# A change to a kernel

A Trainium2 kernel in Tile. Each change is traced through the code before it is run; then its result is given, and at the end why.

## The inputs

From the reference program:

~~~python
D_MODEL = 1024
BATCH = 1
SEQ = 512
DEPTH = 2
N_A_LAYERS = DEPTH // 2
N_B_LAYERS = DEPTH - N_A_LAYERS
N_HEADS = 16
HEAD_DIM = 64
N_KV_GROUPS = 4
HEADS_PER_GROUP = N_HEADS // N_KV_GROUPS
D_FF = 4 * D_MODEL
CONV_WIDTH = 3
CMP_BLOCK = 32
CMP_STRIDE = 16
SEL_BLOCK = 64
SEL_TOP_N = 16
WINDOW = 512
PHI_HIDDEN = 256
N_BUCKETS = 32
MAX_DISTANCE = 128
Q_BLOCK = 128
EPS = 1e-6
NEG_INF = -1e30
FORCED_SCORE = 1e9
kernel_name = "yoco_shortconv_nsa_hybrid"
_drawn_inputs = setup_inputs
def setup_inputs(seed: int = 0) -> dict:
    key = jax.random.key(seed)
    ks = jax.random.split(key, 22)
    f32 = jnp.float32
    D, H, G, dh = D_MODEL, N_HEADS, N_KV_GROUPS, HEAD_DIM
    def nrm(k, shape, scale):
        return jax.random.normal(k, shape, f32) * scale
    return {
        "x": nrm(ks[0], (BATCH, SEQ, D), 1.0),
        "rel_bias": nrm(ks[1], (N_BUCKETS, H), 0.5),
        "norm_mix": 1.0 + nrm(ks[2], (DEPTH, D), 0.1),
        "norm_mlp": 1.0 + nrm(ks[3], (DEPTH, D), 0.1),
        "mlp_w1": nrm(ks[4], (DEPTH, D, D_FF), D ** -0.5),
        "mlp_w2": nrm(ks[5], (DEPTH, D_FF, D), 0.5 * D_FF ** -0.5),
        "a_w_in": nrm(ks[6], (N_A_LAYERS, D, 3 * D), D ** -0.5),
        "a_conv_w": nrm(ks[7], (N_A_LAYERS, CONV_WIDTH, D), CONV_WIDTH ** -0.5),
        "a_w_out": nrm(ks[8], (N_A_LAYERS, D, D), D ** -0.5),
        "kv_norm": 1.0 + nrm(ks[9], (D,), 0.1),
        "w_kv": nrm(ks[10], (D, 6 * G * dh), D ** -0.5),
        "cmp_pe_k": nrm(ks[11], (CMP_BLOCK, dh), 0.1),
        "cmp_pe_v": nrm(ks[12], (CMP_BLOCK, dh), 0.1),
        "phi_k_w1": nrm(ks[13], (CMP_BLOCK * dh, PHI_HIDDEN), (CMP_BLOCK * dh) ** -0.5),
        "phi_k_w2": nrm(ks[14], (PHI_HIDDEN, dh), PHI_HIDDEN ** -0.5),
        "phi_v_w1": nrm(ks[15], (CMP_BLOCK * dh, PHI_HIDDEN), (CMP_BLOCK * dh) ** -0.5),
        "phi_v_w2": nrm(ks[16], (PHI_HIDDEN, dh), PHI_HIDDEN ** -0.5),
        "b_w_qg": nrm(ks[17], (N_B_LAYERS, D, H * dh + 3 * H), D ** -0.5),
        "b_w_o": nrm(ks[18], (N_B_LAYERS, H * dh, D), (H * dh) ** -0.5),
        "final_norm": 1.0 + nrm(ks[19], (D,), 0.1),
    }
def setup_inputs(seed=0):
    import zlib
    import numpy as np
    out = dict(_drawn_inputs(seed))
    spreads = {}
    factors = {'kv_norm': 3.348, 'cmp_pe_k': 8.0, 'cmp_pe_v': 3.63}
    for name, (base, spread) in spreads.items():
        noise = np.random.default_rng([zlib.crc32(name.encode()), seed]).standard_normal(out[name].shape)
        drawn = base * np.exp(spread * noise) if base else spread * noise
        out[name] = __import__('jax').numpy.asarray(drawn.astype(out[name].dtype))
    for name, factor in factors.items():
        out[name] = (out[name] * factor).astype(out[name].dtype)
    return out
~~~

## The kernel

This version passes the check below. Parts that the changes do not touch are left out, as marked.

~~~python
import math
from contextlib import ExitStack
import numpy as np
import concourse.bass as bass
import concourse.tile as tile
from concourse import mybir
from concourse._compat import with_exitstack
F32 = mybir.dt.float32
F16 = mybir.dt.float16
AF = mybir.ActivationFunctionType
OP = mybir.AluOpType
PSUM = bass.MemoryType.PSUM
DRAM = bass.MemoryType.DRAM
S, D, F, H, G, DH = 512, 1024, 4096, 16, 4, 64
EPS = 1e-6
SW = 256.0
SW2 = 1024.0
SX = 4.0
SY = 16.0
SR = 16.0
SQ = 64.0
SK = 4.0
SP = 1024.0
SV = 16.0
SO = 16.0
SL = SQ * SK
NEG = -1e30 * SL
PAD = 143
EXT = PAD + S
TW = 528
def onehot_buckets():
    dist = np.arange(S).astype(np.int32)
    logd = np.log(np.maximum(dist, 1).astype(np.float32) / np.float32(16))
    large = 16 + (logd / np.float32(math.log(128 / 16)) * np.float32(16)).astype(np.int32)
    b = np.where(dist < 16, dist, np.minimum(large, 31))
    return (np.arange(32)[:, None] == b[None, :]).astype(np.float32)
@with_exitstack
def body(ctx, tc, x, rel_bias, norm_mix, norm_mlp, mlp_w1, mlp_w2, a_w_in, a_conv_w, a_w_out,
         kv_norm, w_kv, cmp_pe_k, cmp_pe_v, phi_k_w1, phi_k_w2, phi_v_w1, phi_v_w2,
         b_w_qg, b_w_o, final_norm, ident_c, onehot_c, out):
    nc = tc.nc
    PE, ACT, DVE, POOL = nc.tensor, nc.scalar, nc.vector, nc.gpsimd
    pool = lambda name, **k: tc.tile_pool(name=name, bufs=1, **k)
# ... lines 44 to 46 left out
    psum = ctx.enter_context(pool("psum", space=PSUM))
    dram = ctx.enter_context(pool("dram", space=DRAM))
    turn = [0]
    def bank(tag, shape=(128, 512)):
        n = {"a": 2, "b": 2, "c": 2, "d": 1, "e": 1}[tag]
        return psum.tile(list(shape), F32, name=tag, bufs=n)
    def acc():
        turn[0] += 1
        return bank("aabbcc"[turn[0] % 6])
    pieces = []
    def cols(w, c0, n, scale, k0=0, kn=8):
        pieces.append((w[k0 * 128:(k0 + kn) * 128, c0:c0 + n].rearrange("(c p) n -> p c n", p=128),
                       (kn, n), scale))
    def up_pair(w, m):
        v = w.rearrange("(c p) (j m n) -> p c j m n", p=128, j=2, n=128)
        for k in (0, 4):
            pieces.append((v[:, k:k + 4, :, m, :], (4, 256), SW))
    def down_blocks(w, p, half):
        v = w.rearrange("(j c p) n -> c p j n", j=2, p=128)
        for c in range(8 * half, 8 * half + 8, 2):
            pieces.append(([v[c + k, :, :, p * 256:(p + 1) * 256] for k in range(2)], None, SW2))
    def mlp_pieces(layer):
        for half in range(2):
            for p in range(8 * half, 8 * half + 8):
                up_pair(mlp_w1[layer], p)
            for p in range(4):
                down_blocks(mlp_w2[layer], p, half)
    def block(w, c0, scale=SW, k0=0, kn=8):
        for k in range(k0, k0 + kn, 4):
            cols(w, c0, 256, scale, k, 4)
# ... lines 77 to 79 left out
    for p in range(1, 4):
        for part in (1, 2, 0):
            block(a_w_in[0], part * D + p * 256)
    for p in range(4):
        block(a_w_out[0], p * 256)
    mlp_pieces(0)
    block(w_kv, 512)
    block(b_w_qg[0], 0)
    cols(b_w_qg[0], 1024, 48, SW)
    block(w_kv, 768)
    block(b_w_qg[0], 256)
    block(w_kv, 1024)
    block(w_kv, 1280)
    block(b_w_qg[0], 512)
    block(w_kv, 0)
    block(phi_k_w1, 0, SW, 0, 16)
    cols(phi_k_w2, 0, 64, SW, 0, 2)
    block(w_kv, 256)
    block(phi_v_w1, 0, SW, 0, 16)
    cols(phi_v_w2, 0, 64, SW, 0, 2)
    block(b_w_qg[0], 768)
    for g in range(0, 4, 2):
        for p in range(4):
            cols(b_w_o[0], p * 256, 256, SW, 2 * g, 4)
    mlp_pieces(1)
    NS, NW, AHEAD, PIECE = 3, 4, 2, 1024
    NS2, NW2, AHEAD2, PIECE2 = 3, 4, 3, 2048
    W_SUMS = ((OP.add, 4, 0, 2), (OP.subtract, 5, 4, 1), (OP.subtract, 6, 1, 0), (OP.subtract, 7, 3, 5))
    R_SUMS = ((OP.subtract, 4, 0, 1), (OP.subtract, 5, 2, 4), (OP.subtract, 6, 2, 0), (OP.subtract, 7, 3, 5))
    PRODUCTS = ((1, 1), (3, 3), (5, 5), (6, 6), (4, 4), (7, 2), (2, 7))
    staged, ready = {}, {}
    pos = {"dma": 0, "cv": 0, "use": 0}
    def blocked(i):
        return pieces[i][1] is None
    def load_piece():
        i = pos["dma"]
        if i >= len(pieces):
            return
        src, shape, _ = pieces[i]
        if shape is None:
            t = wk[0].tile([128, PIECE2], F32, name="wst2", bufs=NS2)
            for k, u in enumerate(src):
                nc.sync.dma_start(t[:, k * PIECE:k * PIECE + 512].rearrange("p (j n) -> p j n", j=2), u)
        else:
            t = wpool.tile([128, PIECE], F32, name="wst", bufs=NS)
            a, n = shape
            v = t[:, :a * n].rearrange("p (a n) -> p a n", a=a)
            if len(src.shape) == 4:
                v = v.rearrange("p a (j n) -> p a j n", j=2)
                for j in range(2):
                    nc.sync.dma_start(v[:, :, j], src[:, :, j])
            else:
                nc.sync.dma_start(v, src)
        staged[i] = t
        pos["dma"] += 1
    def convert_piece(step=1024):
        i = pos["cv"]
        if i >= len(pieces):
            return
        _, shape, sc = pieces[i]
        t = staged.pop(i)
        pos["cv"] += 1
        if shape is None:
# ... lines 143 to 145 left out
            hi, lo = (wk[0].tile([128, 2, 7, 128], F16, name=n, bufs=NW2) for n in ("whi2", "wlo2"))
# ... lines 147 to 150 left out
        else:
            a, n = shape
            hi = wpool.tile([128, PIECE], F16, name="whi", bufs=NW)
            lo = wpool.tile([128, PIECE], F16, name="wlo", bufs=NW)
            for s in range(0, a * n, step):
                e = min(s + step, a * n)
                w = t[:, s:e]
                ACT.activation(hi[:, s:e], w, AF.Copy, scale=sc)
                DVE.scalar_tensor_tensor(lo[:, s:e], w, sc, hi[:, s:e], op0=OP.mult, op1=OP.subtract)
                yield
            r = lambda w: w[:, :a * n].rearrange("p (a n) -> p a n", a=a)
            ready[i] = (r(hi), r(lo))
        while pos["dma"] < len(pieces):
# ... lines 164 to 167 left out
    def next_piece():
        i = pos["use"]
        pos["use"] += 1
        while i not in ready:
            for _ in convert_piece():
                pass
        return ready.pop(i)
    def ahead():
        while pos["cv"] < len(pieces) and pos["cv"] < pos["use"] + (AHEAD2 if blocked(pos["cv"]) else AHEAD):
            yield from convert_piece()
    def drain(gen):
        for _ in gen:
            pass
    first = tc.tile_pool(name="first", bufs=1)
    wk = [first.__enter__()]
    ones = const.tile([128, 1], F32, name="ones")
    DVE.memset(ones, 1.0)
    zero = const.tile([128, 1], F32, name="zero")
    DVE.memset(zero, 0.0)
    eps = const.tile([128, 1], F32, name="eps")
    DVE.memset(eps, EPS)
    idle = wk[0].tile([128, S], F16, name="idle")
    DVE.memset(idle, 0.0)
    def keep_busy(n):
        for _ in range(n):
            PE.matmul(bank("c"), idle[:, 0:128], idle, start=True, stop=True)
    keep_busy(7)
    warm = const.tile([128, 1], F32, name="warm")
    ACT.activation(warm, ones, AF.Square)
    ident = const.tile([128, 128], F32, name="ident")
    nc.sync.dma_start(ident, ident_c)
    vec_in = wk[0].tile([64, 128], F32, name="vec_in")
# ... lines 200 to 204 left out
    xt4 = wk[0].tile([128, 4, D], F32, name="xt")
    xt = [xt4[:, t] for t in range(4)]
    x4 = x[0].rearrange("(t p) d -> p t d", p=128)
    def load_x(c0, c1):
        hs = slice(c0 * 128, c1 * 128)
        nc.sync.dma_start(xt4[:, :, hs], x4[:, :, hs])
# ... lines 211 to 217 left out
    onehot = wk[0].tile([32, S], F32, name="onehot")
    nc.gpsimd.dma_start(onehot, onehot_c)
    relb = wk[0].tile([32, H], F32, name="relb")
    nc.gpsimd.dma_start(relb, rel_bias)
    pe_in = wk[0].tile([16, 2, 128], F32, name="pe_in")
    nc.gpsimd.dma_start(pe_in[:, 0], cmp_pe_k.rearrange("(c r) d -> c (r d)", r=2))
    nc.gpsimd.dma_start(pe_in[:, 1], cmp_pe_v.rearrange("(c r) d -> c (r d)", r=2))
    X = const.tile([128, 8, S], F32, name="X")
    vec = const.tile([128, 64], F32, name="vec")
# ... lines 227 to 231 left out
    def new_split(p, name, bufs=1):
        return tuple(p.tile([128, 8, S], F16, name=name + e, bufs=bufs) for e in "hl")
    def split_gain(dst, c, src, gname):
        g = vec[:, gain[gname] + c:gain[gname] + c + 1]
        hi = ACT.activation(dst[0][:, c], src, AF.Copy, scale=g)
        DVE.scalar_tensor_tensor(dst[1][:, c], src, g, dst[0][:, c], op0=OP.mult, op1=OP.subtract)
        return hi
    def rstd_of(ss):
        n = ss.shape[1]
        r = work.tile([128, n], F32, name="rs_r", bufs=2)
        ACT.activation(r, ss, AF.Sqrt, bias=eps, scale=1.0 / D)
        a = work.tile([128, n], F32, name="rs_a", bufs=2)
        DVE.tensor_scalar(a, ss, -0.5 / D, -0.5 * EPS, op0=OP.mult, op1=OP.add)
        DVE.reciprocal(r, r)
        t = work.tile([128, n], F32, name="rs_t", bufs=2)
        DVE.tensor_tensor(t, r, r, op=OP.mult)
        DVE.tensor_tensor(t, t, a, op=OP.mult)
        DVE.scalar_tensor_tensor(r, t, 1.5, r, op0=OP.add, op1=OP.mult)
        return r
    def broadcast_rows(r):
        p = bank("e")
        for t in range(4):
            PE.transpose(p[:, t * 128:(t + 1) * 128], r[:, t:t + 1].to_broadcast([128, 128]), ident)
        return p
    def row_tile(p, scale):
        t = work.tile([128, S], F32, name="rb", bufs=3)
        ACT.activation(t, p, AF.Copy, scale=scale)
        return t
    class SumSq:
        def __init__(self):
            self.acc = work.tile([128, S], F32, name="ssacc", bufs=1)
            self.n = 0
        def add(self, src):
            if self.n == 0:
                ACT.activation(self.acc, src, AF.Square)
            else:
                q = work.tile([128, S], F32, name="sq", bufs=1)
                ACT.activation(q, src, AF.Square)
                DVE.tensor_tensor(self.acc, self.acc, q, op=OP.add)
            self.n += 1
        def rstd(self):
            p = bank("d")
            for t in range(4):
                PE.matmul(p[:, t:t + 1], self.acc[:, t * 128:(t + 1) * 128], ones, start=True, stop=True)
            self.r = rstd_of(p[:, 0:4])
    def mm3(ps, w, xs, start, stop):
        PE.matmul(ps, w[0], xs[0], start=start, stop=False)
        PE.matmul(ps, w[0], xs[1], start=False, stop=False)
        PE.matmul(ps, w[1], xs[0], start=False, stop=stop)
    def pair(xs, ps, kn=8, mid=None):
        for c in range(kn):
            if c % 4 == 0:
                if c:
                    drain(ahead())
                w = next_piece()
            if c == 5 and mid:
                mid()
            for m in range(2):
                mm3(ps[m], [u[:, c % 4, m * 128:(m + 1) * 128] for u in w], [u[:, c] for u in xs],
                    c == 0, c == kn - 1)
    def ftile(name, bufs=2, n=S):
        return wk[0].tile([128, n], F32, name=name, bufs=bufs)
    def split_to(hi, lo, src, scale=1.0):
        ACT.activation(hi, src, AF.Copy, scale=scale)
        if scale == 1.0:
            DVE.tensor_tensor(lo, src, hi, op=OP.subtract)
        else:
            DVE.scalar_tensor_tensor(lo, src, scale, hi, op0=OP.mult, op1=OP.subtract)
    xs = new_split(wk[0], "x0")
    def x_chunk(c):
        p = bank("de"[c % 2])
        for t in range(4):
            last = PE.transpose(p[:, t * 128:(t + 1) * 128], xt[t][:, c * 128:(c + 1) * 128], ident)
        if c == 0:
            with tc.issue_after(last.ins):
                keep_busy(5)
        hi = split_gain(xs, c, p, "mix0")
        DVE.tensor_copy(X[:, c], p)
        return hi
    def x_rstd():
        ss0 = work.tile([128, 4], F32, name="ss0")
        for t in range(4):
            junk = wk[0].tile([128, D], F32, name="junk", bufs=1)
            ACT.activation(junk, xt[t], AF.Square, accum_out=ss0[:, t:t + 1])
        return rstd_of(ss0)
    ys = new_split(wk[0], "y")
    for p in range(4):
# ... lines 319 to 322 left out
            def first_pairs(dst, w, c):
                part = 1 if dst is pc else 2 if dst is pu else 0
                for m in range(2):
                    mm3(dst[m], [u[:, part, m * 128:(m + 1) * 128] for u in w], [u[:, c] for u in xs],
                        c == 0, c == 7)
# ... lines 328 to 344 left out
        if p == 1:
            ext = wk[0].tile([H, EXT], F32, name="ext")
# ... lines 347 to 350 left out
            ext_d = dram.tile([H, EXT], F32, name="ext_d")
            nc.scalar.dma_start(ext_d, ext)
            pet = const.tile([128, 2, 16], F32, name="pet")
# ... lines 354 to 390 left out
    def residual_in(ps, ch, scale):
        DVE.scalar_tensor_tensor(X[:, ch], ps, scale, X[:, ch], op0=OP.mult, op1=OP.add)
# ... lines 393 to 406 left out
    def mlp_up(xs, ss, rh, half, rb):
        turn[0] = 1
        for p in range(8):
# ... lines 410 to 416 left out
            t = wk[0].tile([128, 2, S], F32, name="ml_t", bufs=1)
            for m in range(2):
                DVE.scalar_tensor_tensor(t[:, m], ph[m], 0.0, rb, op0=OP.max, op1=OP.mult)
            z = wk[0].tile([128, 8, 256], F32, name="ml_z", bufs=2)
# ... lines 421 to 426 left out
    def combine(p, acc7, done):
# ... lines 428 to 431 left out
        both = X[:, 2 * p:2 * p + 2, n2]
        def stt(o, ps, y):
            DVE.scalar_tensor_tensor(o, ps, sc, y, op0=OP.mult, op1=OP.add)
        p1 = wk[0].tile([128, 256], F32, name="dn_p", bufs=1)
        ACT.activation(p1, P1, AF.Copy, scale=sc)
        wv = wk[0].tile([128, 2, 256], F32, name="dn_w", bufs=1)
# ... lines 438 to 440 left out
        E = DVE
# ... lines 442 to 446 left out
        E.tensor_tensor(both, both, wv, op=OP.add)
# ... lines 448 to 450 left out
        if done:
            yield from done(p)
    def mlp_down(rh, done, mid=None, last=None):
        post = iter(())
        for p in range(4):
            bk = [bank(g) for g in ("aabb" if p % 2 == 0 else "ccde")]
            acc7 = [bk[i // 2][:, (i % 2) * 256:(i % 2) * 256 + 256] for i in range(7)]
            def product(i, c, w):
                a, b = PRODUCTS[i]
                wh, wl = (u[:, a - 1] for u in w)
                xh, xl = (u[:, c, b - 1] for u in rh)
                other = i % 2 == 1
                PE.matmul(acc7[i], wh, xh, start=c == 0 and not other, stop=False, skip_group_check=other)
                PE.matmul(acc7[i], wh, xl, start=False, stop=False, skip_group_check=other)
                PE.matmul(acc7[i], wl, xh, start=False, stop=c == 7, skip_group_check=other)
# ... lines 466 to 486 left out
    def first_half(hp, xs, ss):
        rh = tuple(hp.tile([128, 8, 7, 256], F16, name=n) for n in ("rh", "rl"))
        rb = mlp_up(xs, ss, rh, 0, None)
        mlp_down(rh, None)
        mlp_up(xs, ss, rh, 1, rb)
        return rh
# ... lines 493 to 498 left out
        def done_a(p):
            for m in range(2):
                ss.add(X[:, 2 * p + m])
            for m in range(2):
                yield
                split_gain(xkv, 2 * p + m, X[:, 2 * p + m], "kv")
        mlp_down(rh, done_a)
    with pool("attn") as ap:
# ... lines 507 to 510 left out
        KD = ap.tile([128, 2, 2, G, S], F16, name="KD")
        VT = ap.tile([128, 4, 2, 512], F16, name="VT")
        GT = ap.tile([128, 4, 48], F32, name="GT")
        KC = ap.tile([128, 2, G, 32], F16, name="KC")
        VC = ap.tile([128, 2, G, 4, 64], F16, name="VC")
        Qs = {}
        TG, TC = {}, {}
        any_ = const.tile([128, 1], F32, name="any")
        DVE.memset(any_, 1.0)
        DVE.memset(any_[0:31], 0.0)
        hmask = const.tile([128, 4], F32, name="hmask")
# ... lines 522 to 525 left out
        def load_T(g):
            t = ap.tile([128, 4, TW], F32, name="T", bufs=2)
            nc.scalar.dma_start(t, bass.AP(tensor=ext_d.tensor, offset=ext_d.offset + 4 * g * EXT,
                                           ap=[[1, 128], [EXT, 4], [1, TW]]))
            TG[g] = t
            if g % 2 == 0:
                TC[g // 2] = ap.tile([128, 2, 4, 32], F32, name="Tc", bufs=2)
            DVE.tensor_copy(TC[g // 2][:, g % 2], t[:, :, 0:512:16])
        load_T(0)
        rbk = rbq = rtok = None
        def rows_after_first():
            nonlocal rbk, rbq, rtok
            r = ss.r
            pr = broadcast_rows(r)
            rbk = row_tile(pr, SK / (SW * SX))
            rbq = row_tile(pr, SQ / 8.0 / (SW * SX))
            rtok = ap.tile([128, 2, 4], F32, name="rtok")
            DVE.tensor_scalar(rtok[:, 0], r, SV / (SW * SX), None, op0=OP.mult)
            DVE.tensor_scalar(rtok[:, 1], r, 1.0 / (SW * SX), None, op0=OP.mult)
        def scaled(ps, rb):
            t = ftile("at_s", 3)
            DVE.tensor_tensor(t, ps, rb, op=OP.mult)
            return t
        lead_in = [True]
        oturn = [0]
        def obank():
            oturn[0] += 1
            return bank("de"[oturn[0] % 2])
        def abank():
            return acc() if lead_in[0] else bank("a")
# ... lines 556 to 571 left out
        def ahead_fine():
            while pos["cv"] < min(pos["use"] + AHEAD, len(pieces)):
                yield from convert_piece(512)
        def keys(br):
            po = yield from gated_pair(xkv, ss.rstd if rbk is None else None)
            if rbk is None:
                rows_after_first()
            for m in range(2):
                t = scaled(po[m], rbk)
                for s in range(2):
                    g, r = 2 * m + s, slice(64 * s, 64 * s + 64)
                    o = slice(64 - 64 * s, 128 - 64 * s)
                    ACT.activation(KD[r, br, 0, g], t[r], AF.Copy)
                    ACT.activation(KD[o, br, 0, g], t[r], AF.Copy)
                    DVE.tensor_tensor(KD[r, br, 1, g], t[r], KD[r, br, 0, g], op=OP.subtract)
                    DVE.tensor_tensor(KD[o, br, 1, g], t[r], KD[r, br, 0, g], op=OP.subtract)
                yield
        def values(br):
            ws = [next_piece(), next_piece()]
            cv = ahead_fine()
            b0, b1 = abank(), abank()
            ps = [b0[:, 0:256], b0[:, 256:512], b1[:, 0:256], b1[:, 256:512]]
            for t in range(4):
                for c in range(8):
                    lx = [u[:, c, t * 128:(t + 1) * 128] for u in xkv]
                    w = ws[c // 4]
                    PE.matmul(ps[t], lx[0], w[0][:, c % 4], start=c == 0, stop=False)
                    PE.matmul(ps[t], lx[0], w[1][:, c % 4], start=False, stop=False)
                    PE.matmul(ps[t], lx[1], w[0][:, c % 4], start=False, stop=c == 7)
                    next(cv, None)
                    yield 0.33
            drain(cv)
            for t in range(4):
                hi = VT[:, t, 0, br * 256:br * 256 + 256]
                lo = VT[:, t, 1, br * 256:br * 256 + 256]
                ACT.activation(hi, ps[t], AF.Copy, scale=rtok[:, 0, t:t + 1])
                DVE.scalar_tensor_tensor(lo, ps[t], rtok[:, 0, t:t + 1], hi, op0=OP.mult, op1=OP.subtract)
            yield
        def gates():
            w = next_piece()
            pg = abank()
            for t in range(4):
                for c in range(8):
                    lx = [u[:, c, t * 128:(t + 1) * 128] for u in xq]
                    o = pg[:, t * 48:(t + 1) * 48]
                    PE.matmul(o, lx[0], w[0][:, c], start=c == 0, stop=False)
                    PE.matmul(o, lx[0], w[1][:, c], start=False, stop=False)
                    PE.matmul(o, lx[1], w[0][:, c], start=False, stop=c == 7)
                yield
            for t in range(4):
                ACT.activation(GT[:, t], pg[:, t * 48:(t + 1) * 48], AF.Sigmoid, bias=zero, scale=rtok[:, 1, t:t + 1])
            DVE.tensor_scalar(GT, GT, SO / (SP * SV), None, op0=OP.mult)
            gc = GT[:, 0].rearrange("p (h b) -> p h b", b=3)[:, :, 0]
            DVE.tensor_scalar(gc, gc, any_, None, op0=OP.mult)
            yield
        def queries(g):
            po = yield from gated_pair(xq)
            q = ap.tile([128, 4, S], F16, name="Q", bufs=4)
            for m in range(2):
                t = scaled(po[m], rbq)
                for s in range(2):
                    h, r = 2 * m + s, slice(64 * s, 64 * s + 64)
                    o = slice(64 - 64 * s, 128 - 64 * s)
                    ACT.activation(q[r, h], t[r], AF.Copy)
                    POOL.tensor_tensor(q[o, h], t[r], q[r, h], op=OP.subtract)
                yield
            Qs[g] = q
        def raw(which):
            po = yield from gated_pair(xkv)
            kr = ap.tile([128, 2, 8, S], F16, name="big", bufs=1)
            DVE.memset(kr[:, :, 4], 0.0)
            DVE.memset(kr[64:128, :, 0:4, S - 1:S], 0.0)
            for half in range(2):
                at = slice(half, S, 64)
                split_to(kr[:, 0, 4, at], kr[:, 1, 4, at], pet[:, which, 8 * half:8 * half + 8], SK)
            for m in range(2):
                t = ftile("at_s", 3)
                by_stride = lambda a: a.rearrange("p (b r) -> p r b", r=16)
                DVE.tensor_tensor(t.rearrange("p (r b) -> p r b", r=16), by_stride(po[m]), by_stride(rbk),
                                  op=OP.mult)
                hl = ap.tile([128, 4, S], F16, name="kr_hl", bufs=1)[:, 0:2]
                split_to(hl[:, 0], hl[:, 1], t)
                for s in range(2):
                    g, r = 2 * m + s, slice(64 * s, 64 * s + 64)
                    nc.sync.dma_start(kr[0:64, :, g, :], hl[r])
                    nc.sync.dma_start(kr[64:128, :, g, 0:S - 32], hl[r, :, 32:S])
                    nc.sync.dma_start(kr[64:128, :, g, S - 32:S - 1], hl[r, :, 1:32])
                yield
            KRs[which] = kr
        KRs = {}
        def phi(which):
            kr = KRs[which]
            ph = [bank("a"), bank("a")]
            for quarter in range(4):
                w = next_piece()
                cv = ahead_fine()
                for c in range(4):
                    cc = 4 * quarter + c
                    at = 64 * (cc % 8) + cc // 8
                    rhs = [kr[:, hl, 0:5, at:at + 31] for hl in range(2)]
                    for m in range(2):
                        o = ph[m][:, 0:155].rearrange("p (g j) -> p g j", g=5)
                        mm3(o, [u[:, c, m * 128:(m + 1) * 128] for u in w], rhs, cc == 0, cc == 15)
                        next(cv, None)
                    yield 0.42
                drain(cv)
            hs = ap.tile([128, 2, 2, G, 32], F16, name="phi_h", bufs=1)
            DVE.memset(hs[:, :, :, :, 31:32], 0.0)
            for m in range(2):
                bias = ap.tile([128, 2], F32, name="phi_b", bufs=2)
                ACT.activation(bias[:, 0:1], ph[m][:, 124:125], AF.Copy)
                ACT.activation(bias[:, 1:2], ph[m][:, 124:125], AF.Copy, scale=0.5 / (SW * SK))
                t = ap.tile([128, G, 31], F32, name="phi_t", bufs=2)
                v = ph[m][:, 0:124].rearrange("p (g j) -> p g j", g=4)
                ACT.activation(t, v, AF.Tanh, bias=bias[:, 1:2], scale=0.5 / (SW * SK))
                ACT.activation(t, t, AF.Identity, bias=ones)
                DVE.scalar_tensor_tensor(t, v, bias[:, 0:1], t, op0=OP.add, op1=OP.mult)
                split_to(hs[:, m, 0, :, 0:31], hs[:, m, 1, :, 0:31], t, 0.5 * SR / (SW * SK))
            for _ in range(4):
                yield
            w = next_piece()
            if which == 0:
                pk = bank("c")
                w2 = [ap.tile([128, 2, 2, 64], F16, name=f"phi_w2{i}") for i in range(2)]
                for i in range(2):
                    for d in range(2):
                        DVE.tensor_copy(w2[i][:, :, d], w[i])
                for m in range(2):
                    mm3(pk[:, 0:128], [u[:, m].rearrange("p a b -> p (a b)") for u in w2],
                        [hs[:, m, i].rearrange("p g j -> p (g j)") for i in range(2)], m == 0, m == 1)
                split_to(KC[:, 0], KC[:, 1], pk[:, 0:128].rearrange("p (g j) -> p g j", g=4), SK / (SR * SW))
                yield
            else:
                pv = bank("c")
                hd = ap.tile([128, 4, S], F16, name="kr_hl", bufs=1).rearrange(
                    "p (m i) (g h n) -> p m i g h n", m=2, g=G, h=4)
                for m in range(2):
                    for i in range(2):
                        DVE.tensor_copy(hd[:, m, i], hs[:, m, i][:, :, None, :].to_broadcast([128, G, 4, 32]))
                for g in range(4):
                    o = pv[:, g * 64:(g + 1) * 64]
                    for m in range(2):
                        lh = [hd[:, m, i, g].rearrange("p h n -> p (h n)") for i in range(2)]
                        PE.matmul(o, lh[0], w[0][:, m], start=m == 0, stop=False)
                        PE.matmul(o, lh[0], w[1][:, m], start=False, stop=False)
                        PE.matmul(o, lh[1], w[0][:, m], start=False, stop=m == 1)
                for g in range(4):
                    t = ftile("at_s", 3)[:, 0:256].rearrange("p (h d) -> p h d", h=4)
                    DVE.tensor_tensor(t, pv[:, None, g * 64:(g + 1) * 64].to_broadcast([128, 4, 64]),
                                      hmask[:, :, None].to_broadcast([128, 4, 64]), op=OP.mult)
                    split_to(VC[:, 0, g], VC[:, 1, g], t)
                yield
            drain(ahead())
        done = set()
        oT = {}
        ss2 = SumSq()
        xm = None
        def out_proj(g):
            for p in range(4):
# ... lines 731 to 733 left out
                for c in range(4):
                    for m in range(2):
                        mm3(po[m], [u[:, c, m * 128:(m + 1) * 128] for u in w], [u[:, 2 * g + c] for u in ot],
                            c == 0, c == 3)
                        next(cv, None)
                        yield 0.65
                for m in range(2):
# ... lines 741 to 746 left out
                drain(cv)
        def marked(name, gen):
            yield from gen
            done.add(name)
        for k in (keys(0), marked("q0", queries(0)), gates()):
            drain(k)
        lead_in[0] = False
        og, parts, keep = {}, {}, {}
        def add_parts(g, n, qb, src, scale):
            if (g // 2, qb) not in og:
                og[g // 2, qb] = ap.tile([128, 2, 256], F32, name="o", bufs=6)
            dst = og[g // 2, qb][:, g % 2:g % 2 + n].rearrange("p g (h d) -> p (g h) d", d=64)
            nb, nh = src.shape[1], src.shape[2]
            was = [parts.get((g + i, qb), 0) for i in range(n)]
            assert n == 1 or len({w > 0 for w in was}) == 1
            for i in range(n):
                parts[g + i, qb] = was[i] + 1
            flat = lambda u: u.rearrange("p b h d -> p (b h) d")
            sc = scale[:, :, None].to_broadcast([128, nb * nh, 64])
            if not was[0] and nb == 1:
                DVE.tensor_tensor(dst, flat(src), sc, op=OP.mult)
                return
            t = ap.tile([128, 512], F32, name="o_t", bufs=1)[:, 0:nb * nh * 64].rearrange(
                "p (b h d) -> p b h d", b=nb, d=64)
            DVE.tensor_tensor(flat(t), flat(src), sc, op=OP.mult)
            if not was[0]:
                POOL.tensor_tensor(dst, t[:, 0], t[:, 1], op=OP.add)
            else:
                for b in range(nb):
                    POOL.tensor_tensor(dst, dst, t[:, b], op=OP.add)
        def all_parts(g):
            return 3 if g < 2 else 2
        def finish(g, n, qb):
            nonlocal ot
            if ot is None:
                o16 = ap.tile([128, 2, 8, S], F16, name="big", bufs=1)
                ot = (o16[:, 0], o16[:, 1])
            p = bank("c")
            for j in range(n):
                for i in range(2):
                    PE.transpose(p[:, (2 * j + i) * 128:(2 * j + i + 1) * 128],
                                 og[g // 2, qb][:, (g + j) % 2, i * 128:(i + 1) * 128], ident)
            d = [u[:, 2 * g:2 * (g + n), qb * 128:(qb + 1) * 128] for u in ot]
            split_to(d[0], d[1], p[:, 0:n * 256].rearrange("p (i q) -> p i q", i=2 * n))
            for j in range(n):
                finished[g + j] += 1
            if finished[0] == finished[1] == 4:
                done.add("o1")
        finished = [0] * 4
        class Full:
            def __init__(self, g, qb, br, heads):
                self.g, self.qb, self.br, self.heads = g, qb, br, heads
                self.nb = qb + 1
                self.nk = 128 * self.nb
                self.w = self.nk * len(heads)
            def need(self):
                return [f"q{self.g}"] + (["k1"] if self.br else [])
            def need3(self):
                return [f"v{self.br}"]
            def key(self):
                return (self.g, self.qb, self.br if self.g < 2 else None)
            def st0(self):
                g, qb, br, nk = self.g, self.qb, self.br, self.nk
                if self.key() not in keep:
                    keep[self.key()] = [None, ap.tile([128, 8], F32, name="l", bufs=6)]
                l = keep[self.key()][1]
                s = bank("b")
                for j, h in enumerate(self.heads):
                    q = Qs[g][:, h, qb * 128:(qb + 1) * 128]
                    o = s[:, j * nk:(j + 1) * nk]
                    PE.matmul(o, q, KD[:, br, 0, g, :nk], start=True, stop=False)
                    PE.matmul(o, q, KD[:, br, 1, g, :nk], start=False, stop=True)
                lg = ftile("at_s", 3)
                mn = ap.tile([128, 4], F32, name="at_m", bufs=3)
                self.p = ftile("at_p", 3)
                lo = 128 * qb + PAD
                for j, h in enumerate(self.heads):
                    w = slice(j * nk, (j + 1) * nk)
                    DVE.tensor_tensor_reduce(lg[:, w], s[:, w], TG[g][:, h, lo:lo - nk:-1], -1.0 / SL, 3e38,
                                             OP.add, OP.min, mn[:, j:j + 1])
                    ACT.activation(self.p[:, w], lg[:, w], AF.Exp, bias=mn[:, j:j + 1], scale=-1.0,
                                   accum_out=l[:, br * 4 + h:br * 4 + h + 1])
            def st1(self):
                pt = bank("c")
                for b in range(self.w // 128):
                    PE.transpose(pt[:, b * 128:(b + 1) * 128], self.p[:, b * 128:(b + 1) * 128], ident)
                self.pt = [ap.tile([128, S], F16, name=n, bufs=3)[:, :self.w] for n in ("at_ph", "at_pl")]
                self.ps = pt[:, :self.w]
                ACT.activation(self.pt[0], self.ps, AF.Copy, scale=SP)
            def st2(self):
                DVE.scalar_tensor_tensor(self.pt[1], self.ps, SP, self.pt[0], op0=OP.mult, op1=OP.subtract)
            def st3(self):
# ... lines 839 to 851 left out
                if self.heads[-1] == 3 and (br == 1 or g < 2):
                    b0, nb = (br, 1) if g < 2 else (0, 2)
                    by = lambda u: u.rearrange("p (b h) -> p b h", h=4)
                    rl = ap.tile([128, 8], F32, name="rl", bufs=2)[:, 0:4 * nb]
# ... lines 856 to 863 left out
            def st4(self):
                if self.last:
                    finish(self.g, 1, self.qb)
        class Cmp:
            def __init__(self, gp, qb):
                self.gp, self.qb = gp, qb
                self.n = 8 * qb + 8
            def need(self):
                return [f"q{2 * self.gp}", f"q{2 * self.gp + 1}", "cmp"]
            def need3(self):
                return []
            def st0(self):
                gp, qb, n = self.gp, self.qb, self.n
                s = bank("b")[:, 0:256].rearrange("p (h n) -> p h n", h=8)
                for j in range(8):
                    g, h = 2 * gp + j // 4, j % 4
                    q = Qs[g][:, h, qb * 128:(qb + 1) * 128]
                    PE.matmul(s[:, j, :n], q, KC[:, 0, g, :n], start=True, stop=False)
                    PE.matmul(s[:, j, :n], q, KC[:, 1, g, :n], start=False, stop=True)
                lg = ftile("at_s", 3)[:, 0:256].rearrange("p (h n) -> p h n", h=8)
                i = 8 * qb + 7
                tc_ = TC[gp].rearrange("p g h n -> p (g h) n")
                tv = tc_[:, :, i::-1] if i - n < 0 else tc_[:, :, i:i - n:-1]
                DVE.tensor_tensor(lg[:, :, :n], s[:, :, :n], tv, op=OP.add)
                mx = ap.tile([128, 8], F32, name="c_m", bufs=2)
                DVE.tensor_reduce(mx, lg[:, :, :n], axis=mybir.AxisListType.X, op=OP.max)
                DVE.tensor_tensor(lg[:, :, :n], lg[:, :, :n], mx[:, :, None].to_broadcast([128, 8, n]),
                                  op=OP.subtract)
                self.p = ftile("at_p", 3)[:, 0:256].rearrange("p (h n) -> p h n", h=8)
                if n < 32:
                    POOL.memset(self.p[:, :, n:], 0.0)
                ACT.activation(self.p[:, :, :n], lg[:, :, :n], AF.Exp, bias=zero, scale=1.0 / SL)
                self.l = ap.tile([128, 8], F32, name="c_l", bufs=4)
                DVE.tensor_reduce(self.l, self.p[:, :, :n], axis=mybir.AxisListType.X, op=OP.add)
            def st1(self):
                pt = bank("c")
                for j in range(2):
                    PE.transpose(pt[:, j * 128:(j + 1) * 128],
                                 self.p[:, 4 * j:4 * j + 4].rearrange("p h n -> p (h n)"), ident)
                self.pt = [ap.tile([128, S], F16, name=n, bufs=3)[:, 0:256] for n in ("at_ph", "at_pl")]
                self.ps = pt[:, 0:256]
                ACT.activation(self.pt[0], self.ps, AF.Copy, scale=SP)
            def st2(self):
                DVE.scalar_tensor_tensor(self.pt[1], self.ps, SP, self.pt[0], op0=OP.mult, op1=OP.subtract)
            def st3(self):
# ... lines 909 to 917 left out
                rl = ap.tile([128, 8], F32, name="rlc", bufs=2)
# ... lines 919 to 922 left out
                gs = [2 * gp, 2 * gp + 1]
                if len({parts.get((g, qb), 0) > 0 for g in gs}) == 1:
                    add_parts(2 * gp, 2, qb, src, rl)
                else:
                    for j, g in enumerate(gs):
                        add_parts(g, 1, qb, src[:, :, 4 * j:4 * j + 4], rl[:, 4 * j:4 * j + 4])
                self.last = [g for g in gs if parts[g, qb] == all_parts(g)]
            def st4(self):
                if self.last:
                    finish(self.last[0], len(self.last), self.qb)
        def heads_of(qb):
            n = max(1, 4 >> qb) if qb < 2 else 1
            return [tuple(range(h, h + n)) for h in range(0, 4, n)]
        def branch(g, br):
            return [Full(g, qb, br, hs) for qb in range(4) for hs in heads_of(qb)]
        def both(g, order):
            return [Full(g, qb, br, hs) for qb in order for br in range(2) for hs in heads_of(qb)]
        def mixed(items, extra, start, step):
            r = []
            for i, it in enumerate(items):
                k, m = divmod(i - start, step)
                if i >= start and m == 0 and k < len(extra):
                    r.append(extra[k])
                r.append(it)
            assert len(r) == len(items) + len(extra)
            return r
        A = branch(0, 0) + branch(1, 0) + branch(0, 1) + branch(1, 1)
        B = mixed(both(2, (0, 1, 2, 3)), [Cmp(0, qb) for qb in range(4)], 10, 3)
        C = mixed(both(3, (3, 2, 1, 0)), [Cmp(1, qb) for qb in (3, 2, 1, 0)], 4, 4)
        items = A + B + C
        at_item = {len(A) - 7: lambda: load_T(2), len(A) + 1: lambda: load_T(3)}
        load_T(1)
        def background():
            yield from marked("v0", values(0))
            yield from marked("q1", queries(1))
            yield from marked("k1", keys(1))
            yield from marked("v1", values(1))
            yield from marked("q2", queries(2))
            yield from raw(0)
            yield from phi(0)
            yield from raw(1)
            yield from marked("cmp", phi(1))
            yield from marked("q3", queries(3))
            while "o1" not in done:
                yield "wait"
            yield from out_proj(0)
        bg = background()
        def ensure(names):
            for k in names:
                while k not in done:
                    if next(bg, "end") in ("wait", "end"):
                        raise RuntimeError(k)
        lead = {1: 2, 2: 3, 3: 4, 4: 6}
        credit = 0.0
        for i in range(len(items) + 6):
            if i < len(items):
                ensure(items[i].need())
                at_item.get(i, lambda: None)()
                items[i].st0()
            credit += 1.25 if "q3" not in done else 0.9
            while credit > 0.0:
                u = next(bg, "end")
                if u in ("wait", "end"):
                    credit = 0.0
                else:
                    credit -= u or 0.1
            for s in (1, 2, 3, 4):
                j = i - lead[s]
                if 0 <= j < len(items):
                    if s == 3:
                        ensure(items[j].need3())
                    getattr(items[j], f"st{s}")()
        for _ in bg:
            pass
        lead_in[0] = True
# ... lines 998 to 1001 left out
    with pool("hidden_b") as hp:
        wk[0] = hp
        rh = first_half(hp, xs, ss)
        xt = [work.tile([128, 2, D], F32, name=n) for n in ("xsh", "xsl")]
        xt = [xt[t // 2][:, t % 2] for t in range(4)]
        fng = [work.tile([128, S], F32, name="rb", bufs=3) for _ in range(2)]
        for half in range(2):
            nc.gpsimd.dma_start(fng[half], bass.AP(tensor=final_norm.tensor, offset=final_norm.offset + half * S,
                                                   ap=[[0, 128], [1, S]]))
        ssf = work.tile([128, 4, 5], F32, name="ssf")
        DVE.memset(ssf, 0.0)
        def gains(p, n=2):
            return fng[p // 2][:, (p % 2) * 256:(p % 2) * 256 + n * 128]
        def square(v, t, k):
            junk = hp.tile([128, 2, S], F32, name="ml_t", bufs=1)[:, 0, 0:v.shape[1]]
            ACT.activation(junk, v, AF.Square, accum_out=ssf[:, t, k:k + 1])
        def turn_tokens(ps, t, tiles):
            for m, ch in enumerate(tiles):
                PE.transpose(ps[:, m * 128:(m + 1) * 128], X[:, ch, t * 128:(t + 1) * 128], ident)
        def token_major(p, h, tag):
            ps = bank(tag)
            for i in range(2):
                turn_tokens(ps[:, i * 256:(i + 1) * 256], 2 * h + i, (2 * p, 2 * p + 1))
            for i in range(2):
                t = 2 * h + i
                v, o = ps[:, i * 256:(i + 1) * 256], xt[t][:, p * 256:(p + 1) * 256]
                square(v, t, p)
                ACT.activation(o, v, AF.Copy)
                POOL.tensor_tensor(o, o, gains(p), op=OP.mult)
        def mid_b(p):
            if p:
                for h in range(2):
                    token_major(p - 1, h, "a" if p % 2 else "c")
        def done_b(p):
            yield
        def store(h, late=None):
            sst = work.tile([128, 2], F32, name="sst", bufs=2)
            DVE.tensor_reduce(sst, ssf[:, 2 * h:2 * h + 2], axis=mybir.AxisListType.X, op=OP.add)
            r = rstd_of(sst)
            for i in range(2):
# ... lines 1042 to 1050 left out
                DVE.tensor_scalar(b, b, r[:, i:i + 1], None, op0=OP.mult)
                nc.sync.dma_start(out[0, t * 128:(t + 1) * 128, :], xt[t])
        def last_b(acc7, product):
            sc = 1.0 / (SR * SW2)
# ... lines 1055 to 1057 left out
            def stt(o, ps, y):
                DVE.scalar_tensor_tensor(o, ps, sc, y, op0=OP.mult, op1=OP.add)
            p1 = hp.tile([128, 256], F32, name="dn_p", bufs=1)
            wv = hp.tile([128, 2, 256], F32, name="dn_w", bufs=1)
            both = X[:, 6:8, n2]
            product(0)
            ACT.activation(p1, P1, AF.Copy, scale=sc)
# ... lines 1065 to 1098 left out
_INS = ["x", "rel_bias", "norm_mix", "norm_mlp", "mlp_w1", "mlp_w2", "a_w_in", "a_conv_w", "a_w_out",
        "kv_norm", "w_kv", "cmp_pe_k", "cmp_pe_v", "phi_k_w1", "phi_k_w2", "phi_v_w1", "phi_v_w2",
        "b_w_qg", "b_w_o", "final_norm"]
_OUTS = [((1, 512, 1024), "float32")]
def kernel(**inputs):
# ... lines 1104 to 1110 left out
    for name in _INS + list(consts):
# ... lines 1112 to 1114 left out
        args.append(nc.dram_tensor(key, a.shape, _mybir.dt.from_np(a.dtype), kind="ExternalInput").ap())
    for i, (shape, dt) in enumerate(_OUTS):
        args.append(nc.dram_tensor(f"out_{i}_dram", shape, getattr(_mybir.dt, dt), kind="ExternalOutput").ap())
# ... lines 1118 to 1122 left out
~~~

## The check

Each version is built for the chip and then run in the instruction-level simulator with its race detector on. The run must end, and the outputs must be finite and agree with the reference within bounds. A version can fail by a data race, a semaphore race, a deadlock, NaN or inf, wrong values, a read of memory that it has not written, or a refusal by the build. The simulator fills memory that was never written with NaN and refuses most reads of bytes that still belong to an earlier tile. Tile gives a tile its slot at its first write; tiles of one tag take their slots in the order in which the code first writes them, while other ready work may be reordered; a deadlock over slots is found when the kernel is built.

## Change 1, to the kernel above

~~~diff
--- before.py
+++ after.py
@@ -90,8 +90,8 @@
     block(b_w_qg[0], 256)
     block(w_kv, 1024)
     block(w_kv, 1280)
+    block(w_kv, 0)
     block(b_w_qg[0], 512)
-    block(w_kv, 0)
     block(phi_k_w1, 0, SW, 0, 16)
     cols(phi_k_w2, 0, 64, SW, 0, 2)
     block(w_kv, 256)
@@ -649,13 +649,14 @@
                 by_stride = lambda a: a.rearrange("p (b r) -> p r b", r=16)
                 DVE.tensor_tensor(t.rearrange("p (r b) -> p r b", r=16), by_stride(po[m]), by_stride(rbk),
                                   op=OP.mult)
-                hl = ap.tile([128, 4, S], F16, name="kr_hl", bufs=1)[:, 0:2]
+                hl = ap.tile([128, 2, S], F16, name="kr_hl", bufs=2)
                 split_to(hl[:, 0], hl[:, 1], t)
                 for s in range(2):
                     g, r = 2 * m + s, slice(64 * s, 64 * s + 64)
-                    nc.sync.dma_start(kr[0:64, :, g, :], hl[r])
-                    nc.sync.dma_start(kr[64:128, :, g, 0:S - 32], hl[r, :, 32:S])
-                    nc.sync.dma_start(kr[64:128, :, g, S - 32:S - 1], hl[r, :, 1:32])
+                    q = (nc.sync, nc.gpsimd)[s]
+                    q.dma_start(kr[0:64, :, g, :], hl[r])
+                    q.dma_start(kr[64:128, :, g, 0:S - 32], hl[r, :, 32:S])
+                    q.dma_start(kr[64:128, :, g, S - 32:S - 1], hl[r, :, 1:32])
                 yield
             KRs[which] = kr
         KRs = {}
@@ -681,7 +682,7 @@
                 bias = ap.tile([128, 2], F32, name="phi_b", bufs=2)
                 ACT.activation(bias[:, 0:1], ph[m][:, 124:125], AF.Copy)
                 ACT.activation(bias[:, 1:2], ph[m][:, 124:125], AF.Copy, scale=0.5 / (SW * SK))
-                t = ap.tile([128, G, 31], F32, name="phi_t", bufs=2)
+                t = ap.tile([128, G, 31], F32, name="phi_t", bufs=1)
                 v = ph[m][:, 0:124].rearrange("p (g j) -> p g j", g=4)
                 ACT.activation(t, v, AF.Tanh, bias=bias[:, 1:2], scale=0.5 / (SW * SK))
                 ACT.activation(t, t, AF.Identity, bias=ones)
@@ -692,7 +693,8 @@
             w = next_piece()
             if which == 0:
                 pk = bank("c")
-                w2 = [ap.tile([128, 2, 2, 64], F16, name=f"phi_w2{i}") for i in range(2)]
+                w2 = [ap.tile([128, S], F16, name=n, bufs=3)[:, 0:256].rearrange("p (m a b) -> p m a b", m=2, a=2)
+                      for n in ("at_ph", "at_pl")]
                 for i in range(2):
                     for d in range(2):
                         DVE.tensor_copy(w2[i][:, :, d], w[i])
@@ -703,15 +705,15 @@
                 yield
             else:
                 pv = bank("c")
-                hd = ap.tile([128, 4, S], F16, name="kr_hl", bufs=1).rearrange(
-                    "p (m i) (g h n) -> p m i g h n", m=2, g=G, h=4)
+                hd = [ap.tile([128, 2, S], F16, name="kr_hl", bufs=2).rearrange(
+                    "p i (g h n) -> p i g h n", g=G, h=4) for _ in range(2)]
                 for m in range(2):
                     for i in range(2):
-                        DVE.tensor_copy(hd[:, m, i], hs[:, m, i][:, :, None, :].to_broadcast([128, G, 4, 32]))
+                        DVE.tensor_copy(hd[m][:, i], hs[:, m, i][:, :, None, :].to_broadcast([128, G, 4, 32]))
                 for g in range(4):
                     o = pv[:, g * 64:(g + 1) * 64]
                     for m in range(2):
-                        lh = [hd[:, m, i, g].rearrange("p h n -> p (h n)") for i in range(2)]
+                        lh = [hd[m][:, i, g].rearrange("p h n -> p (h n)") for i in range(2)]
                         PE.matmul(o, lh[0], w[0][:, m], start=m == 0, stop=False)
                         PE.matmul(o, lh[0], w[1][:, m], start=False, stop=False)
                         PE.matmul(o, lh[1], w[0][:, m], start=False, stop=m == 1)
@@ -748,13 +750,13 @@
         def marked(name, gen):
             yield from gen
             done.add(name)
-        for k in (keys(0), marked("q0", queries(0)), gates()):
+        for k in (keys(0), marked("q0", queries(0)), gates(), marked("v0", values(0))):
             drain(k)
         lead_in[0] = False
         og, parts, keep = {}, {}, {}
         def add_parts(g, n, qb, src, scale):
             if (g // 2, qb) not in og:
-                og[g // 2, qb] = ap.tile([128, 2, 256], F32, name="o", bufs=6)
+                og[g // 2, qb] = ap.tile([128, 2, 256], F32, name="o", bufs=7)
             dst = og[g // 2, qb][:, g % 2:g % 2 + n].rearrange("p g (h d) -> p (g h) d", d=64)
             nb, nh = src.shape[1], src.shape[2]
             was = [parts.get((g + i, qb), 0) for i in range(n)]
@@ -947,20 +949,21 @@
             assert len(r) == len(items) + len(extra)
             return r
         A = branch(0, 0) + branch(1, 0) + branch(0, 1) + branch(1, 1)
-        B = mixed(both(2, (0, 1, 2, 3)), [Cmp(0, qb) for qb in range(4)], 10, 3)
+        B = mixed(both(2, (0, 1, 2, 3)), [Cmp(0, qb) for qb in range(4)], 14, 2)
         C = mixed(both(3, (3, 2, 1, 0)), [Cmp(1, qb) for qb in (3, 2, 1, 0)], 4, 4)
         items = A + B + C
         at_item = {len(A) - 7: lambda: load_T(2), len(A) + 1: lambda: load_T(3)}
         load_T(1)
         def background():
-            yield from marked("v0", values(0))
             yield from marked("q1", queries(1))
             yield from marked("k1", keys(1))
             yield from marked("v1", values(1))
+            yield from raw(0)
             yield from marked("q2", queries(2))
-            yield from raw(0)
             yield from phi(0)
             yield from raw(1)
+            for _ in range(4):
+                yield "rest"
             yield from marked("cmp", phi(1))
             yield from marked("q3", queries(3))
             while "o1" not in done:
@@ -972,26 +975,31 @@
                 while k not in done:
                     if next(bg, "end") in ("wait", "end"):
                         raise RuntimeError(k)
-        lead = {1: 2, 2: 3, 3: 4, 4: 6}
         credit = 0.0
-        for i in range(len(items) + 6):
-            if i < len(items):
-                ensure(items[i].need())
-                at_item.get(i, lambda: None)()
-                items[i].st0()
-            credit += 1.25 if "q3" not in done else 0.9
-            while credit > 0.0:
-                u = next(bg, "end")
-                if u in ("wait", "end"):
-                    credit = 0.0
-                else:
-                    credit -= u or 0.1
-            for s in (1, 2, 3, 4):
-                j = i - lead[s]
-                if 0 <= j < len(items):
-                    if s == 3:
-                        ensure(items[j].need3())
-                    getattr(items[j], f"st{s}")()
+        with tc.manual_schedule(engines={mybir.EngineType.PE, mybir.EngineType.Activation, mybir.EngineType.DVE}):
+            for i in range(len(items) + 6):
+                def step(n, k):
+                    if 0 <= i - k < len(items):
+                        it = items[i - k]
+                        if n == 3:
+                            ensure(it.need3())
+                        getattr(it, f"st{n}")()
+                if i < len(items):
+                    ensure(items[min(i + 2, len(items) - 1)].need())
+                    ensure(items[i].need())
+                    at_item.get(i, lambda: None)()
+                step(4, 6)
+                step(3, 4)
+                step(1, 2)
+                step(0, 0)
+                step(2, 2)
+                credit += 1.3 if "q3" not in done else 0.85
+                while credit > 0.0:
+                    u = next(bg, "end")
+                    if u in ("wait", "end", "rest"):
+                        credit = 0.0
+                    else:
+                        credit -= u or 0.1
         for _ in bg:
             pass
         lead_in[0] = True
~~~

### Trace

1. The hunks in order.
 - `pieces`: `block(w_kv, 0)` moves ahead of `block(b_w_qg[0], 512)`.
 - `raw`: `kr_hl` becomes `[128, 2, S]` with `bufs=2`; the s=1 copies move to `nc.gpsimd`.
 - `phi`: `phi_t` goes to one slot; `w2` lives in tags `at_ph`/`at_pl`; `hd` becomes two `kr_hl` tiles.
 - Lead-in: `values(0)` is drained before the item loop. Tag `o` goes to 7 slots.
 - `B`: the `Cmp(0, qb)` items are mixed in at start 14, step 2.
 - `background`: no `v0`; `raw(0)` before `q2`; four `"rest"` yields before `phi(1)`.
 - The loop runs under `tc.manual_schedule` for PE, Activation and DVE, in the order st4, st3, st1, st0, st2, background, with `ensure` looking two items ahead.

2. Weight pieces. Does every `next_piece()` meet its own weights? List order: 512, qg 0, gates 48, 768, qg 256, 1024, 1280, w_kv 0, qg 512, phi_k, w_kv 256, phi_v, qg 768, b_w_o. Consumption: keys(0), q0, gates, v0, q1, k1, v1, raw(0), q2, phi(0), raw(1), phi(1), q3, out_proj. The lists agree one for one. `values` holds two pieces with `AHEAD` 2, which is the four slots of `whi`/`wlo`.

3. `raw` copies. `hl[r]` is [64, 2, 512] and `kr[0:64, :, g, :]` is [64, 2, 512]; `hl[r, :, 32:S]` has 480 columns against `0:S - 32`; `1:32` has 31 against `S - 32:S - 1`. Both sides are F16 in SBUF with partitions in dim 0, so a GpSimd-issued DMA neither casts nor touches PSUM. The two queues write different g, hence disjoint bytes. The Trainium skill's DMA page says that queues order nothing and only the full completion count does; all these destinations and the `hl` sources are tiles, so Tile places those waits. `DVE.memset(kr[64:128, :, 0:4, S - 1:S], 0.0)` covers the one column left by the copies, and the zeroed and split g=4 plane is unchanged.

4. `kr_hl` in `phi(1)`. Each tile is 2·512·2 = 2048 B, two of them 4096 B, as before. `"p i (g h n)"` gives 4·4·32 = 512. The writes `hd[m][:, i]` fill [128, 4, 4, 32] for m, i in 0..1; the reads `hd[m][:, i, g]` give 128 columns. First writes go hd[0], then hd[1], after the two `hl` tiles of `raw(1)`, whose readers are DMAs already issued in program order. No unwritten part is read.

5. `phi_t` with one slot: m=0 ends with `split_to(... t ...)` on ACT and DVE; m=1 starts with the Tanh on ACT. The release lies earlier in each queue than the wait, so this only serialises.

6. Could `w2` jam `at_ph`? Under fixed engine order no slot wait may need a later instruction on the same engine. At step(1, 2) of iteration i, item i-4 has been through st3, so item i-3 is live and i-2 is added: two live. Background then takes a third slot for `w2`, whose readers, the `mm3` calls, follow directly. If `phi(0)` instead runs from `ensure` at the head of i, live are i-3 and i-4, again leaving one. The same holds inside step 3 before `st3`. For `at_pl` the first write is st2, in the same iteration. The view `[:, 0:256]` as m a b is 2·2·64, fully written by the d and i loops before the matmuls. Body of st3 is partly left out; its printed role as last user of `self.pt` is assumed only to that extent.

7. Other rotations under the new order. `at_p`: st1(i-2) precedes st0(i), so i-1 and i are live against 3 slots. Bank `c`: st1 takes one, st2 reads it in the same iteration; finish and phi use theirs in place. Bank `b`: used and read within st0. Bank `a`: after lead-in, a pair per background unit, sequential. `c_l`: Cmp items sit three apart, live four iterations, so two against 4.

8. Tag `o`, 7 slots for 8 keys. A creates (0,0..3). `both(2)` has 2+4+8+8 = 22 items; extras enter before items 14, 16, 18, 20, at B positions 14, 17, 20, 23, and the assertion on length holds. Keys (1,0), (1,1), (1,2) come at items 1, 5, 13: seven live. The next key, (1,3), comes at item 21, B position 25, in st3 at offset 29. `Cmp(0, 0)` at position 14 has st4 at offset 20 and releases (0,0). So an eighth tile is never demanded while seven are live. Six slots would have failed here; seven close it.

9. Tag `big`: kr(0), kr(1), o16. Does `finish` ever write o16 before `phi(1)` is emitted? Counts of 3 for g<2 and 2 otherwise always include a Cmp part, and `Cmp.need` holds `"cmp"`, marked only after `phi(1)`. kr(1)'s memset follows `phi(0)`'s matmuls. Closed.

10. `T`, two slots. A has 44 items; `load_T(2)` at 37, last `TG[0]` use at item 32; `load_T(3)` at 45, last `TG[1]` use at 43. The ACT-issued DMA waits for DVE reads that precede it. `st0` first reads `TG[2]` at item 44, after the load.

11. `values(0)` early. `rtok` is written by `rows_after_first` within `keys(0)`, drained first. `abank()` is `acc()` here and gives two banks in rotation; later `"a"` tiles wait for readers already emitted. Within a bank, the t groups run one after another, so a start flag does not cut an open sum. `v0` is marked, so `need3` is met.

12. Generator control. `"rest"` is a string; the credit loop tests it before `credit -= u`, and `ensure` passes over it. Names asked for (q3, cmp at latest) all precede the `"wait"` loop, so no RuntimeError. After the loop `"o1"` is done, since Cmp(0,3) finishes within `len(items) + 6`, so `for _ in bg` ends. `step` reads the current `i` and is called at once.

13. Pool is outside the manual set. `POOL.memset(self.p[:, :, n:], 0.0)` may be the first write of an `at_p` tile; it waits for a release by an earlier PE transpose, and ACT's Exp is a later writer of other columns. The `o_t` tile's next DVE write waits for Pool adds emitted before it. All edges point backwards, so no cycle appears.

14. SBUF. Growth: `o` +2048, `w2` −1024, `phi_t` −512 after padding: +512 B. Printed totals: const 16384+256+512+192+128 = 17472; wpool 12288+16384 = 28672; work without `xsh`/`xsl` 10624; xkv and xq 32768, if both are resident; attention pool KD 16384, VT 8192, GT 768, KC 512, VC 4096, T 16896, Tc 2048, rtok 32, Q 16384, big 16384, kr_hl 4096, phi_h 1024, phi_b 64, phi_t 512, o 14336, o_t 2048, at_s, at_p and at_ph/pl 18432, small 608, = 122816. Sum 212352 against about 212,800 (about 208 KiB), about 450 B free. Pool definitions and some tiles are left out, so the sum is only indicative; it does not show an overflow.

15. Weighing. No printed line leads to a fault. The riskiest new access is the `w2` tile in the rotating `at_ph` slots under fixed order, closed by `step(3, 4)` preceding `step(1, 2)`. What remains is the narrow SBUF margin and the unseen parts of st3 and `gated_pair`. The forecast is a pass.

Verdict before the run: it passes the check (chance of passing: 80 in 100).

### Result

The version passed the check. It also gave the right result on a Trainium2 chip.

## Why change 1 passed

A near version deadlocked:

~~~text
DeadlockException: Deadlock detected!
Tile o_7860 (needed by I-7863, InstTensorTensor from kernel.py::774) is waiting for a slot of tag 'o' (without tag= or offset=, a tile's tag is its name) of pool 'attn' (bufs=6); all of that tag's slots are held by o_5103, o_5186, o_5341, o_5517, o_7186, o_7346.
Tile wst_8414 (needed by I-8415, InstDMACopy from kernel.py::132) is waiting for a slot of tag 'wst' (without tag= or offset=, a tile's tag is its name) of pool 'weights' (bufs=3); all of that tag's slots are held by wst_7651, wst_7695, wst_7846.
[cut]
~~~

From that version to this one:

~~~diff
--- before.py
+++ after.py
@@ -683,5 +683,5 @@
                 ACT.activation(bias[:, 0:1], ph[m][:, 124:125], AF.Copy)
                 ACT.activation(bias[:, 1:2], ph[m][:, 124:125], AF.Copy, scale=0.5 / (SW * SK))
-                t = ap.tile([128, G, 31], F32, name="phi_t", bufs=2)
+                t = ap.tile([128, G, 31], F32, name="phi_t", bufs=1)
                 v = ph[m][:, 0:124].rearrange("p (g j) -> p g j", g=4)
                 ACT.activation(t, v, AF.Tanh, bias=bias[:, 1:2], scale=0.5 / (SW * SK))
@@ -694,5 +694,6 @@
             if which == 0:
                 pk = bank("c")
-                w2 = [ap.tile([128, 2, 2, 64], F16, name=f"phi_w2{i}") for i in range(2)]
+                w2 = [ap.tile([128, S], F16, name=n, bufs=3)[:, 0:256].rearrange("p (m a b) -> p m a b", m=2, a=2)
+                      for n in ("at_ph", "at_pl")]
                 for i in range(2):
                     for d in range(2):
@@ -756,5 +757,5 @@
         def add_parts(g, n, qb, src, scale):
             if (g // 2, qb) not in og:
-                og[g // 2, qb] = ap.tile([128, 2, 256], F32, name="o", bufs=6)
+                og[g // 2, qb] = ap.tile([128, 2, 256], F32, name="o", bufs=7)
             dst = og[g // 2, qb][:, g % 2:g % 2 + n].rearrange("p g (h d) -> p (g h) d", d=64)
             nb, nh = src.shape[1], src.shape[2]
~~~

The weak place is tag `o` under a fixed order. `add_parts` creates an `o` tile per `(g // 2, qb)`; `finish` reads it last.

In A, four are made, (0,0) to (0,3). With `10, 3` replaced by `14, 2`, the Cmp(0, qb) items sit at B positions 14, 17, 20 and 23. Group 2 makes (1,0), (1,1), (1,2) in `step(3, 4)` at offsets 5, 9 and 17. Cmp(0,0) adds at offset 18, and its `finish` frees (0,0) at offset 20. Seven are live; `bufs=7` holds them. (1,3) comes at offset 29.

The near version had `bufs=6`: the message's six holders fit four of A and two of group 2, with `o_7860` likely (1,2). For g=2 its first writer is `POOL.tensor_tensor(dst, t[:, 0], t[:, 1], op=OP.add)`. Pool is outside the manual set, yet likely `o_t` (`bufs=1`) closes the cycle: the DVE write for Cmp(0,0) needs the tile that this Pool add still must read. The original put Cmp(0,0) at position 10, st4 at 16, and (1,2) at 19, so six sufficed.

The rule, from the message: a tile waits for a slot of its tag. The `w2` and `phi_t` cuts likely pay for the seventh slot in SBUF.

The trace in hindsight. Step 8 decided it: seven live tiles, and "Six slots would have failed here", which the near run confirms. Its offsets 20 and 29 recount correctly.

One false statement, step 7: "Cmp items sit three apart". That holds in B only; in C, with `4, 4`, they sit at 4, 9, 14 and 19, five apart, and seven apart across the boundary. At most two `c_l` tiles are still live.

Step 14's 212352 B recounts and leaves about 450 B free, but rests on left-out pools; the pass settles only that the kernel fits. Undoing both cuts would add 1536 B, over that margin if the sum is complete (not run). Step 6 leaned on the partly left-out st3. The pass settles the `at_ph` and Pool ordering doubts; the chip result was right too.

To carry over. When work items are moved and engines are put under a fixed order, recount for each rotating tag how many tiles are created before the stage that last reads the oldest one, and compare with `bufs`. Include helper tags such as `o_t`, which can bind an engine outside the fixed set.
